# A change to a kernel

A Trainium2 kernel in Tile. Each change is traced through the code before it is run; then its result is given, and at the end why.

## The inputs

From the reference program:

~~~python
D_MODEL = 1024
BATCH = 1
SEQ = 256
DEPTH = 2
CHUNK = 64
HEAD_DIM = 64
ROT_DIM = HEAD_DIM // 4
ROPE_THETA = 500000.0
N_HEADS_A = 6
N_HEADS_B = 5
N_HEADS_C = 5
WIDTH_A = N_HEADS_A * HEAD_DIM
WIDTH_B = N_HEADS_B * HEAD_DIM
WIDTH_C = N_HEADS_C * HEAD_DIM
MIX_WIDTH = WIDTH_A + WIDTH_B + WIDTH_C
IDX_HEADS = 8
IDX_DIM = 64
TOPK_MAX = 256
PREV_CHUNKS = 8
BAND = (PREV_CHUNKS + 1) * CHUNK
REL_CLIP = 128
Q_BLOCK = 128
N_BRANCH = 3
FFN_HIDDEN = -(-8 * D_MODEL // (3 * 256)) * 256
RMS_EPS = 1e-6
FORGET_BIAS_LO = 2.0
FORGET_BIAS_HI = 6.0
SPLIT_SIZES = (WIDTH_A, WIDTH_A, WIDTH_A, IDX_HEADS * IDX_DIM, IDX_DIM, IDX_HEADS,
               3 * WIDTH_B, 3 * WIDTH_C, N_HEADS_C, N_BRANCH * D_MODEL)
IN_WIDTH = sum(SPLIT_SIZES)
kernel_name = 'hybrid_gated_streaming_encoder'
_drawn_inputs = setup_inputs
def setup_inputs(seed: int = 0) -> dict:
    key = jax.random.key(seed)
    ks = jax.random.split(key, 16)
    f32 = jnp.float32
    D = D_MODEL
    nrm = jax.random.normal
    x = nrm(ks[0], (BATCH, SEQ, D), f32)
    c = nrm(ks[1], (BATCH, D), f32)
    offset = jax.random.randint(ks[2], (BATCH, 1), 0, 4096, dtype=jnp.int32)
    positions = offset + jnp.arange(SEQ, dtype=jnp.int32)[None, :]
    ada_w = 0.5 * D ** -0.5 * nrm(ks[3], (DEPTH, D, 6 * D), f32)
    ada_b = 0.01 * nrm(ks[4], (DEPTH, 6 * D), f32)
    norm1_g = 1.0 + 0.05 * nrm(ks[5], (DEPTH, D), f32)
    w_in = D ** -0.5 * nrm(ks[6], (DEPTH, D, IN_WIDTH), f32)
    f_off = sum(SPLIT_SIZES[:8])
    forget_b = jax.random.uniform(ks[7], (DEPTH, N_HEADS_C), f32, FORGET_BIAS_LO, FORGET_BIAS_HI)
    b_in = (0.01 * nrm(ks[8], (DEPTH, IN_WIDTH), f32)).at[:, f_off:f_off + N_HEADS_C].add(forget_b)
    rel_bias = 0.5 * nrm(ks[9], (DEPTH, N_HEADS_B, 2 * REL_CLIP + 1), f32)
    w_branch = WIDTH_B ** -0.5 * nrm(ks[10], (DEPTH, MIX_WIDTH, D), f32)
    w_out = D ** -0.5 * nrm(ks[11], (DEPTH, D, D), f32)
    norm2_g = 1.0 + 0.05 * nrm(ks[12], (DEPTH, D), f32)
    w_ffn_in = D ** -0.5 * nrm(ks[13], (DEPTH, D, 2 * FFN_HIDDEN), f32)
    w_ffn_out = FFN_HIDDEN ** -0.5 * nrm(ks[14], (DEPTH, FFN_HIDDEN, D), f32)
    final_g = 1.0 + 0.05 * nrm(ks[15], (D,), f32)
    return {'x': x, 'c': c, 'positions': positions, 'ada_w': ada_w, 'ada_b': ada_b,
            'norm1_g': norm1_g, 'w_in': w_in, 'b_in': b_in, 'rel_bias': rel_bias,
            'w_branch': w_branch, 'w_out': w_out, 'norm2_g': norm2_g,
            'w_ffn_in': w_ffn_in, 'w_ffn_out': w_ffn_out, 'final_g': final_g}
def setup_inputs(seed=0):
    import zlib
    import numpy as np
    out = dict(_drawn_inputs(seed))
    spreads = {}
    factors = {'ada_b': 3.546, 'norm1_g': 3.352, 'rel_bias': 2.782}
    for name, (base, spread) in spreads.items():
        noise = np.random.default_rng([zlib.crc32(name.encode()), seed]).standard_normal(out[name].shape)
        drawn = base * np.exp(spread * noise) if base else spread * noise
        out[name] = __import__('jax').numpy.asarray(drawn.astype(out[name].dtype))
    for name, factor in factors.items():
        out[name] = (out[name] * factor).astype(out[name].dtype)
    return out
~~~

## The kernel

This version passes the check below. Parts that the changes do not touch are left out, as marked.

~~~python
import math
from contextlib import ExitStack
import numpy as np
import concourse.bass as bass
import concourse.tile as tile
from concourse import mybir
from concourse._compat import with_exitstack
from concourse.masks import make_identity
F32 = mybir.dt.float32
F32R = mybir.dt.float32r
I32 = mybir.dt.int32
AF = mybir.ActivationFunctionType
OP = mybir.AluOpType
PSUM = bass.MemoryType.PSUM
P = 128
D = 1024
S = 256
T = 2
DEPTH = 2
KT = D // P
HD = 64
FFN = 2816
FKT = FFN // P
W_A, W_BC = 384, 320
H_A, H_BC = 6, 5
IN_WIDTH = 6733
EPS = 1e-6
TOPK = 64
ROT, HALF = 16, 8
MASKED = -1e30
NOT_ADMITTED = -3.0e38
TAKEN = -3.3e38
O_QA, O_KA, O_VA, O_QI, O_KI = 0, 384, 768, 1152, 1664
O_B, O_C, O_F, O_G = 1736, 2696, 3656, 3661
IN_BLOCKS = [
# ... lines 36 to 39 left out
FFN_BLOCKS = [(o, min(512, FFN - o)) for o in range(0, FFN, 512)]
FFN_OUT_UNITS = [(k0, 4, cb) for k0 in range(0, FKT - 6, 4) for cb in range(2)] + [
    (k0, n, cb) for cb in range(2) for k0, n in ((FKT - 6, 4), (FKT - 2, 2))]
ADA_ORDER = ["sc1", "sh1", "g1", "sc2", "sh2", "g2"]
ADA_COL = {"sh1": 0, "sc1": 1, "g1": 2, "sh2": 3, "sc2": 4, "g2": 5}
BRANCH_ROWS = [(0, W_A), (W_A, W_BC), (W_A + W_BC, W_BC)]
def _in_offsets():
    off, out = 0, []
    for _, _, w in IN_BLOCKS:
        out.append(off)
        off += D * w
    return out, off
IN_OFF, IN_SIZE = _in_offsets()
@with_exitstack
def hybrid_encoder(ctx: ExitStack, tc: tile.TileContext, a):
    nc = tc.nc
    RAW_BUFS, SPLIT_BUFS = 3, 6
    const = ctx.enter_context(tc.tile_pool(name="const", bufs=1))
    mods = ctx.enter_context(tc.tile_pool(name="mods", bufs=2))
    rows = ctx.enter_context(tc.tile_pool(name="rows", bufs=1))
    rawp = ctx.enter_context(tc.tile_pool(name="rawp", bufs=RAW_BUFS))
    splitp = ctx.enter_context(tc.tile_pool(name="splitp", bufs=SPLIT_BUFS))
    work = ctx.enter_context(tc.tile_pool(name="work", bufs=2))
    small = ctx.enter_context(tc.tile_pool(name="small", bufs=4))
    psum = ctx.enter_context(tc.tile_pool(name="psum", bufs=1, space=PSUM))
    ctx.enter_context(tc.manual_schedule())
    def ps_gemm(w):
        return psum.tile([P, 512], F32, tag="g", name="ps_g", bufs=4)[:, :w]
    def ps_x():
        return psum.tile([P, 512], F32, tag="x", name="ps_x", bufs=4)
    def flat(src, off, dims):
        return bass.AP(tensor=src.tensor, offset=src.offset + off, ap=dims)
    plan = []
    st_load, st_item, st_piece = [0], [0], [0]
    raws, ready = {}, []
    pieces_out, pieces_done = [0], [0]
    def emit_load(i):
        it = plan[i]
        if it[0] == "w":
            _, src, off, nk, w = it
        else:
            _, l, name, cb, kg = it
            src, nk, w = a["ada_w"], 4, 512
            off = ((l * 6 + ADA_ORDER.index(name)) * 2 + cb) * 2 * P * 2048 + kg * P * 2048
        raw = rawp.tile([P, 4 * 512], F32, tag="raw", name="raw")
        nc.sync.dma_start(raw[:, :nk * w], flat(src, off, [[nk * w, P], [1, nk * w]]))
        raws[i] = raw
    def pump(limit=99):
        while st_load[0] < len(plan) and st_load[0] < st_item[0] + RAW_BUFS:
            emit_load(st_load[0])
            st_load[0] += 1
        while limit > 0 and st_item[0] < len(plan) and pieces_out[0] - pieces_done[0] < SPLIT_BUFS:
            i = st_item[0]
            it = plan[i]
            limit -= 1
            if it[0] == "w":
                _, src, off, nk, w = it
                k = st_piece[0]
                n = min(2, nk - k)
                hi = splitp.tile([P, 2 * 512], F32R, tag="whi", name="whi")[:, :n * w]
                lo = splitp.tile([P, 2 * 512], F32R, tag="wlo", name="wlo")[:, :n * w]
                r = raws[i][:, k * w:(k + n) * w]
                nc.scalar.activation(hi, r, AF.Copy)
                nc.vector.tensor_sub(lo, r, hi.bitcast(F32))
                ready.append((hi.rearrange("p (k w) -> p k w", w=w), lo.rearrange("p (k w) -> p k w", w=w), n))
                pieces_out[0] += 1
                st_piece[0] = k + n
                if st_piece[0] < nk:
                    continue
                st_piece[0] = 0
            else:
                ada_mac(*it[1:], raws[i])
            del raws[i]
            st_item[0] += 1
            while st_load[0] < len(plan) and st_load[0] < st_item[0] + RAW_BUFS:
                emit_load(st_load[0])
                st_load[0] += 1
    def get():
        while not ready:
            pump(1)
        return ready.pop(0)
    def done(n=1):
        pieces_done[0] += n
        pump()
    WINDOW = 2
    queue, active = [], []
    def tick():
        while len(active) < WINDOW and queue and not (queue[0] is None and active):
            g = queue.pop(0)
            if g is not None:
                active.append(g)
        for g in list(active):
            try:
                next(g)
            except StopIteration:
                active.remove(g)
    urgent = []
    def beat():
        for g in list(urgent):
            try:
                next(g)
            except StopIteration:
                urgent.remove(g)
        tick()
    def drain(flag=None):
        while (queue or active or urgent) if flag is None else not flag():
            beat()
    cond = const.tile([P, KT], F32, name="cond")
    nc.gpsimd.dma_start(cond, a["cT"])
    x_sb = []
    for t in range(T):
        xt = const.tile([P, D], F32, name=f"x{t}")
        nc.gpsimd.dma_start(xt, a["x"][t * P:(t + 1) * P, :])
        x_sb.append(xt)
    adab = const.tile([P, DEPTH, 6, KT], F32, name="adab")
    nc.gpsimd.dma_start(adab, a["ada_bT"])
    ngain = const.tile([P, DEPTH, 2, KT], F32, name="ngain")
    nc.gpsimd.dma_start(ngain, a["norm_gT"])
    posi = const.tile([P, T], I32, name="posi")
    nc.gpsimd.dma_start(posi, a["posT"])
    nc.scalar.activation(cond, cond, AF.Silu)
    ident = const.tile([P, P], F32, name="ident")
    make_identity(nc, ident)
    ones = const.tile([P, P], F32, name="ones")
    nc.vector.memset(ones, 1.0)
    neghalf = const.tile([P, 1], F32, name="neghalf")
    nc.vector.memset(neghalf, -0.5)
    tri = const.tile([P, P], F32, name="tri")
    causal = const.tile([P, 384], F32, name="causal")
    halfpi = const.tile([P, 1], F32, name="halfpi")
    cc = const.tile([P, T, ROT], F32, name="cc")
    sn = const.tile([P, T, HALF], F32, name="sn")
    nsn = const.tile([P, T, HALF], F32, name="nsn")
    def more_constants():
        nc.vector.memset(halfpi, math.pi / 2)
        nc.gpsimd.affine_select(out=tri, in_=ones, compare_op=OP.is_ge, fill=0.0, base=0,
                                pattern=[[1, P]], channel_multiplier=-1)
        nc.vector.memset(causal, 0.0)
        for o in (0, 256):
            nc.gpsimd.affine_select(out=causal[:, o:o + P], in_=causal[:, o:o + P], compare_op=OP.is_ge,
                                    fill=-MASKED, base=0, pattern=[[-1, P]], channel_multiplier=1)
    def rope_tables():
        inv = small.tile([P, HALF], F32, name="inv", bufs=1)
# ... lines 183 to 185 left out
        posf = small.tile([P, T], F32, name="posf", bufs=1)
        nc.vector.tensor_copy(posf, posi)
        r = small.tile([P, T, HALF], F32, name="ang", bufs=1)
# ... lines 189 to 191 left out
        k = small.tile([P, T, HALF], F32, name="kk", bufs=1)
        kh = small.tile([P, T, HALF], F32, name="kh", bufs=1)
# ... lines 194 to 199 left out
        for i in range(4):
            part = rest if i == 3 else math.floor(rest / 2.0 ** e) * 2.0 ** e
            rest -= part
            e -= 12
# ... lines 204 to 210 left out
        nc.vector.tensor_scalar(nsn, sn, -1.0, None, op0=OP.mult)
    def mm3(ps, lh, ll, wh, wl, start, stop):
        nc.tensor.matmul(ps, lh, wh, start=start, stop=False)
        nc.tensor.matmul(ps, lh, wl, start=False, stop=False)
        nc.tensor.matmul(ps, ll, wh, start=False, stop=stop)
    hT = [const.tile([P, T, KT, P], F32R, name=f"hT{i}") for i in range(2)]
    def evac_split(ps, hi, lo):
        nc.scalar.activation(hi, ps, AF.Copy)
        nc.vector.tensor_sub(lo, ps, hi.bitcast(F32))
    def part(i, t, g):
        return hT[i][:, t, g * 4:g * 4 + 4, :].rearrange("p k q -> p (k q)")
    mod, acc = {}, {}
    def ada_mac(l, name, cb, kg, r):
        if kg == 0:
            acc[0] = work.tile([P, 512], F32, tag="acc", name="acc")
        ac = acc[0]
        for k in range(4):
            s = cond[:, kg * 4 + k:kg * 4 + k + 1]
            wk = r[:, k * 512:(k + 1) * 512]
            if kg == 0 and k == 0:
                nc.vector.tensor_scalar(ac, wk, s, None, op0=OP.mult)
            else:
                nc.vector.scalar_tensor_tensor(ac, wk, s, ac, op0=OP.mult, op1=OP.add)
        if kg == 1:
            urgent.append(ada_sum(l, name, cb, ac))
    def ada_sum(l, name, cb, ac):
        yield
        if cb == 0:
            mod[l, name] = mods.tile([P, KT], F32, tag="m" + name, name="m" + name)
        m = mod[l, name][:, cb * 4:cb * 4 + 4]
        ps = ps_x()
        for j in range(4):
            nc.tensor.matmul(ps[:, j:j + 1], ac[:, j * P:(j + 1) * P], ones[:, 0:1], start=True, stop=True)
        nc.vector.tensor_add(m, ps[:, :4], adab[:, l, ADA_COL[name], cb * 4:cb * 4 + 4])
        if name[:2] == "sc":
            which = int(name[2]) - 1
            nc.vector.scalar_tensor_tensor(m, m, 1.0, ngain[:, l, which, cb * 4:cb * 4 + 4],
                                           op0=OP.add, op1=OP.mult)
        if name[0] != "g":
            return
        yield
        if cb == 0:
            mod[l, name + "row"] = rows.tile([P, D], F32, tag="grow", name="grow")
        ps = ps_x()
        for j in range(4):
            nc.tensor.transpose(ps[:, j * P:(j + 1) * P], m[:, j:j + 1].to_broadcast([P, P]), ident)
        nc.scalar.copy(mod[l, name + "row"][:, cb * 512:(cb + 1) * 512], ps)
    class Norm:
        def __init__(self, t, l=None, which=None):
            self.t, self.l, self.which = t, l, which
            self.sq = small.tile([P, 2], F32, name="sq")
            self.xn = work.tile([P, D], F32, tag="xn", name="xn")
        def square(self, cb):
            cs = slice(cb * 512, (cb + 1) * 512)
            nc.scalar.activation(self.xn[:, cs], x_sb[self.t][:, cs], AF.Square, accum_out=self.sq[:, cb:cb + 1])
        def rstd(self):
            v = small.tile([P, 1], F32, name="var")
            nc.gpsimd.tensor_tensor(v, self.sq[:, 0:1], self.sq[:, 1:2], op=OP.add)
            nc.gpsimd.tensor_scalar(v, v, 1.0 / D, EPS, op0=OP.mult, op1=OP.add)
            self.rs = small.tile([P, 1], F32, name="rs")
            nc.gpsimd.tensor_tensor(self.rs, v, neghalf, op=OP.pow)
        def scale(self):
            nc.vector.tensor_scalar(self.xn, x_sb[self.t], self.rs, None, op0=OP.mult)
        def transpose(self, g):
            ps = ps_x()
            for j in range(4):
                kt = g * 4 + j
                nc.tensor.transpose(ps[:, j * P:(j + 1) * P], self.xn[:, kt * P:(kt + 1) * P], ident)
            return ps
        def modulate(self, g, ps):
            sc, sh = mod[self.l, f"sc{self.which}"], mod[self.l, f"sh{self.which}"]
            h = work.tile([P, 512], F32, tag="h32", name="h32")
            for j in range(4):
                kt = g * 4 + j
                js = slice(j * P, (j + 1) * P)
                if j % 2:
                    nc.scalar.activation(h[:, js], ps[:, js], AF.Identity, bias=sh[:, kt:kt + 1],
                                         scale=sc[:, kt:kt + 1])
                else:
                    nc.vector.tensor_scalar(h[:, js], ps[:, js], sc[:, kt:kt + 1], sh[:, kt:kt + 1],
                                            op0=OP.mult, op1=OP.add)
# ... lines 292 to 294 left out
    def piece_mm(ps, t, kt0, pc, last, act=hT, beats=True):
        wh, wl, n = pc
        for k in range(n):
            kt = kt0 + k
            for tt in ((0, 1) if t is None else (t,)):
                mm3(ps[tt], act[0][:, tt, kt, :], act[1][:, tt, kt, :], wh[:, k], wl[:, k],
                    start=(kt == 0), stop=(kt == last))
            if beats:
                beat()
    def block(w):
        ps = [ps_gemm(w) for _ in range(T)]
        for p in range(4):
            piece_mm(ps, None, 2 * p, get(), KT - 1)
            done()
        return ps
    def residual(l, name, t, cb, ps):
        g = mod[l, name + "row"][:, cb * 512:(cb + 1) * 512]
        xs = x_sb[t][:, cb * 512:(cb + 1) * 512]
        tmp = work.tile([P, 512], F32, tag="tmp", name="tmp")
        nc.vector.tensor_mul(tmp, ps, g)
        nc.vector.tensor_add(xs, xs, tmp)
    def closing(l, name, pso, pcs, k0, last, act, norms, first_w):
        n = sum(pc[2] for pc in pcs[0])
        def run(t, cb, mid=None):
            kt = k0
            for i, pc in enumerate(pcs[cb]):
                piece_mm({t: pso[t, cb]}, t, kt, pc, last, act)
                kt += pc[2]
                if mid is not None and i == 0:
                    mid()
        run(0, 0)
        residual(l, name, 0, 0, pso[0, 0])
        norms[0].square(0)
        run(0, 1)
        residual(l, name, 0, 1, pso[0, 1])
        norms[0].square(1)
        norms[0].rstd()
        norms[0].scale()
        run(1, 0)
        done(len(pcs[0]))
        residual(l, name, 1, 0, pso[1, 0])
        norms[1].square(0)
        if first_w is None:
            norms[0].finish()
            run(1, 1)
            done(len(pcs[1]))
            residual(l, name, 1, 1, pso[1, 1])
            norms[1].square(1)
            norms[1].rstd()
            norms[1].finish()
            return None
        def mid():
            for g in range(2):
                norms[0].modulate(g, norms[0].transpose(g))
        run(1, 1, mid)
        done(len(pcs[1]))
        residual(l, name, 1, 1, pso[1, 1])
        norms[1].square(1)
        norms[1].rstd()
        norms[1].scale()
        ps = [ps_gemm(first_w) for _ in range(T)]
        held = []
        for p in range(4):
            held.append(get())
            piece_mm(ps, 0, 2 * p, held[p], KT - 1, beats=False)
            if p == 2:
                for g in range(2):
                    norms[1].modulate(g, norms[1].transpose(g))
        for p in range(4):
            piece_mm(ps, 1, 2 * p, held[p], KT - 1)
            done()
        return ps
    def mixer(l, ap, first):
        st = {}
        y = [work.tile([P, D], F32, tag="xn", name=f"y{t}") for t in range(T)]
        def bias_row(c0, w):
            b = work.tile([P, 512], F32, tag="brow", name="bias")[:, :w]
            nc.gpsimd.dma_start(b, flat(a["b_in"], l * IN_WIDTH + c0, [[0, P], [1, w]]))
            return b
        def rope(view, t):
            H = view.shape[1]
            xr = view[:, :, 0:ROT]
            ta = ap.tile([P, 8, ROT], F32, tag="ra", name="ra")[:, :H]
            tb = ap.tile([P, 8, ROT], F32, tag="rb", name="rb")[:, :H]
            def bc(v):
                return v[:, None, :].to_broadcast([P, H, v.shape[1]])
            nc.gpsimd.tensor_tensor(ta, xr, bc(cc[:, t]), op=OP.mult)
            nc.gpsimd.tensor_tensor(tb[:, :, :HALF], xr[:, :, HALF:], bc(nsn[:, t]), op=OP.mult)
            nc.gpsimd.tensor_tensor(tb[:, :, HALF:], xr[:, :, :HALF], bc(sn[:, t]), op=OP.mult)
            nc.gpsimd.tensor_tensor(xr, ta, tb, op=OP.add)
        def to_pairs(src, width, dst, scale):
            n = -(-width // P)
            for p0 in range(0, n, 2):
                m = min(2, n - p0)
                ps = ps_x()
                for j in range(m):
                    c = (p0 + j) * P
                    w = min(P, width - c)
                    for t in range(T):
                        nc.tensor.transpose(ps[:w, j * S + t * P:j * S + (t + 1) * P], src[t][:, c:c + w], ident)
                full = [j for j in range(m) if (p0 + j + 1) * P <= width]
                if full:
                    f = len(full)
                    nc.scalar.activation(dst[:, p0:p0 + f, :].rearrange("p a b -> p (a b)"), ps[:, :f * S],
                                         AF.Copy, scale=scale)
                if len(full) < m:
                    w = width - (p0 + m - 1) * P
                    nc.scalar.activation(dst[:w, p0 + m - 1, :], ps[:w, (m - 1) * S:m * S], AF.Copy, scale=scale)
                yield
        def biased(ps, w, b):
            out = []
            for t in range(T):
                pr = ap.tile([P, 512], F32, tag="pr", name="pr", bufs=4)
                nc.vector.tensor_add(pr[:, :w], ps[t], b)
                out.append(pr)
            return out
        def heads(v, H):
            return v.rearrange("p (h d) -> p h d", d=HD)
        def evac(name, w, ps, b):
            if name == "qi":
                pr = biased(ps, w, b)
                for t in range(T):
                    rope(heads(pr[t][:, :512], 8), t)
                yield
                yield
                yield
                st["qi"] = ap.tile([P, 5, S], F32, tag="qiW", name="qiT", bufs=1)[:, :4]
                yield from to_pairs(pr, 512, st["qi"], 1.0)
            elif name == "kwq":
                pr = biased(ps, w, b)
                kk, qb = [], []
                st["wi"] = ap.tile([P, T, 8], F32, name="wi", bufs=1)
                for t in range(T):
                    rope(heads(pr[t][:, :HD], 1), t)
                    k2 = ap.tile([P, P], F32, tag="k2", name="k2")
                    nc.gpsimd.tensor_copy(k2[:, :HD], pr[t][:, :HD])
                    nc.gpsimd.tensor_copy(k2[:, HD:], pr[t][:, :HD])
                    kk.append(k2)
                    nc.vector.tensor_scalar(st["wi"][:, t], pr[t][:, HD:HD + 8], 8 ** -0.5 * 64 ** -0.5, None,
                                            op0=OP.mult)
                    qb.append(pr[t][:, 72:72 + W_BC])
                yield
                st["qb"] = ap.tile([P, 3, S], F32, tag="qT", name="qT")
                yield from to_pairs(qb, W_BC, st["qb"], 0.125)
                yield
                st["ki"] = ap.tile([P, 1, S], F32, name="kiT", bufs=1)
                yield from to_pairs(kk, P, st["ki"], 1.0)
            elif name in ("qa", "ka", "kb", "qc", "kc"):
                pr = biased(ps, w, b)
                yield
                if name[1] == "a":
                    for t in range(T):
                        rope(heads(pr[t][:, :W_A], H_A), t)
                    yield
                    yield
                    yield
                dst = ap.tile([P, 3, S], F32, tag=name[0] + "T", name=name[0] + "T")
                yield from to_pairs(pr, w, dst, 0.125 if name[0] == "q" else 1.0)
                st[name] = dst
            elif name in ("va", "vb", "vf"):
                v = ap.tile([P, T, w], F32, name="v_" + name, bufs=1)
                for t in range(T):
                    nc.vector.tensor_add(v[:, t], ps[t], b)
                st[name] = v
            else:
                g = []
                for t in range(T):
                    gt = ap.tile([P, 512], F32, tag="gate", name="gate", bufs=5)
                    nc.vector.tensor_add(gt, ps[t], b)
                    g.append(gt)
                yield
                for t in range(T):
                    nc.scalar.activation(g[t], g[t], AF.Tanh, scale=0.5)
                st[name] = g
        def scores(q, k, h):
            j, r = h // 2, slice((h % 2) * HD, (h % 2) * HD + HD)
            jk = j if k.shape[1] > 1 else 0
            ps = ps_x()
            nc.tensor.matmul(ps[:, 0:P], q[r, j, 0:P], k[r, jk, 0:P], start=True, stop=True)
            nc.tensor.matmul(ps[:, P:3 * P], q[r, j, P:S], k[r, jk, :], start=True, stop=True)
            return ps
        REG = [slice(0, P), slice(P, 3 * P)]
        def idx_head(h):
            if h == 0:
                st["sc"] = ap.tile([P, 384], F32, name="sc", bufs=1)
            sc = st["sc"]
            ps = scores(st["qi"], st["ki"], h)
            re = ap.tile([P, 384], F32, tag="re", name="re")
            nc.scalar.activation(re, ps[:, :384], AF.Relu)
            yield
            for t in range(T):
                w = st["wi"][:, t, h:h + 1]
                if h == 0:
                    nc.vector.tensor_scalar(sc[:, REG[t]], re[:, REG[t]], w, None, op0=OP.mult)
                else:
                    nc.vector.scalar_tensor_tensor(sc[:, REG[t]], re[:, REG[t]], w, sc[:, REG[t]],
                                                   op0=OP.mult, op1=OP.add)
        def topk(t):
            sc = st["sc"]
            if t == 0:
                st["ma"] = ap.tile([P, 384], F32, name="ma", bufs=1)
                nc.gpsimd.memset(sc[0:HD, HD:P], NOT_ADMITTED)
                nc.gpsimd.memset(sc[0:HD, P + 192:P + 256], NOT_ADMITTED)
                yield
            for i in range(TOPK // 8):
                m8 = small.tile([P, 8], F32, name="m8")
                nc.vector.max(out=m8, in_=sc[:, REG[t]])
                nc.vector.match_replace(out=sc[:, REG[t]], in_to_replace=m8, in_values=sc[:, REG[t]],
                                        imm_value=TAKEN)
                if i % 2:
                    yield
            nc.vector.tensor_scalar(st["ma"][:, REG[t]], sc[:, REG[t]], (NOT_ADMITTED + TAKEN) / 2, MASKED,
                                    op0=OP.is_gt, op1=OP.mult)
        def load_rel():
            st["rel"] = ap.tile([P, H_BC, S], F32, tag="qiW", name="relW", bufs=1)
            nc.gpsimd.dma_start(st["rel"], flat(a["relW"], l * P * H_BC * S, [[H_BC * S, P], [1, H_BC * S]]))
            nc.gpsimd.memset(st["rel"][0:HD, :, 192:256], MASKED)
            return
            yield
        def forget():
            f = ap.tile([P, T, H_BC], F32, name="fl", bufs=1)
            nc.vector.tensor_copy(f, st["vf"][:, :, W_BC:W_BC + H_BC])
            ab = ap.tile([P, T, H_BC], F32, name="fa", bufs=1)
            nc.vector.scalar_tensor_tensor(ab, f, -1.0, f, op0=OP.mult, op1=OP.max)
            nc.scalar.activation(ab, ab, AF.Exp, scale=-1.0)
            nc.scalar.activation(ab, ab, AF.Ln, bias=1.0)
            yield
            yield
            nc.vector.scalar_tensor_tensor(f, f, 0.0, ab, op0=OP.min, op1=OP.subtract)
            yield
            ps = ps_x()
            nc.tensor.matmul(ps[:, 0:H_BC], tri, f[:, 0], start=True, stop=True)
            nc.tensor.matmul(ps[:, 8:8 + H_BC], ones, f[:, 0], start=True, stop=False)
            nc.tensor.matmul(ps[:, 8:8 + H_BC], tri, f[:, 1], start=False, stop=True)
            F = ap.tile([P, T, H_BC], F32, name="F", bufs=1)
            nc.vector.tensor_copy(F, ps[:, 0:16].rearrange("p (t h) -> p t h", t=T)[:, :, :H_BC])
            st["F"] = F
            yield
        def forget_bias(h):
            F = st["F"]
            ps = ps_x()
            for t in range(T):
                nc.tensor.transpose(ps[:, t * P:(t + 1) * P], F[:, t, h:h + 1].to_broadcast([P, P]), ident)
            b = ap.tile([P, 384], F32, tag="cb", name="cb")
            nc.vector.scalar_tensor_tensor(b[:, REG[0]], ps[:, 0:P], F[:, 0, h:h + 1], causal[:, REG[0]],
                                           op0=OP.subtract, op1=OP.add)
            nc.vector.scalar_tensor_tensor(b[:, REG[1]], ps[:, 0:S], F[:, 1, h:h + 1], causal[:, REG[1]],
                                           op0=OP.subtract, op1=OP.add)
            return b
        def head(br, h):
            q, k = st["q" + "abc"[br]], st["k" + "abc"[br]]
# ... lines 546 to 548 left out
            elif br == 1:
                bias = [st["rel"][:, h, P:S], st["rel"][:, h, :]]
            else:
                b = forget_bias(h)
                bias = [b[:, REG[0]], b[:, REG[1]]]
            if h == 0:
                st["o"] = ap.tile([P, T, W_A], F32, tag="o", name="o", bufs=1)
            o = st["o"]
            ps = scores(q, k, h)
            lg = ap.tile([P, 384], F32, tag="lg", name="lg")
            mx = small.tile([P, T], F32, name="mx")
            sm = small.tile([P, T], F32, name="sm")
            for t in range(T):
                nc.vector.tensor_tensor_reduce(out=lg[:, REG[t]], in0=ps[:, REG[t]], in1=bias[t], scale=1.0,
                                               scalar=-3.0e38, op0=OP.subtract if br == 2 else OP.add, op1=OP.max,
                                               accum_out=mx[:, t:t + 1])
            nc.vector.tensor_scalar(mx, mx, -1.0, None, op0=OP.mult)
            for t in range(T):
                nc.scalar.activation(lg[:, REG[t]], lg[:, REG[t]], AF.Exp, bias=mx[:, t:t + 1],
                                     accum_out=sm[:, t:t + 1])
            yield
            yield
            pt = ps_x()
            for i in range(3):
                nc.tensor.transpose(pt[:, i * P:(i + 1) * P], lg[:, i * P:(i + 1) * P], ident)
            pT = ap.tile([P, 384], F32, tag="pT", name="pT")
            nc.scalar.copy(pT, pt[:, :384])
            nc.vector.reciprocal(sm, sm)
            yield
            vs = slice(h * HD, (h + 1) * HD)
            nc.tensor.matmul(pt[:, 384:448], pT[:, 0:P], v[:, 0, vs], start=True, stop=True)
            nc.tensor.matmul(pt[:, 448:512], pT[:, P:2 * P], v[:, 0, vs], start=True, stop=False)
            nc.tensor.matmul(pt[:, 448:512], pT[:, 2 * P:], v[:, 1, vs], start=False, stop=True)
            nc.vector.tensor_mul(o[:, :, vs], pt[:, 384:512].rearrange("p (t d) -> p t d", t=T),
                                 sm[:, :, None].to_broadcast([P, T, HD]))
        def finish(br):
            yield
            o = st["o"]
            width = W_A if br == 0 else W_BC
            oh = ap.tile([P, 3, S], F32R, tag="oh", name="oh")
            ol = ap.tile([P, 3, S], F32R, tag="ol", name="ol")
            for c in range(3):
                w = min(P, width - c * P)
                ps = ps_x()
                for t in range(T):
                    nc.tensor.transpose(ps[:w, t * P:(t + 1) * P], o[:, t, c * P:c * P + w], ident)
                evac_split(ps[:w, :S], oh[:w, c], ol[:w, c])
                yield
            st["oT", br] = (oh, ol)
        def branch(br, cb):
            oh, ol = st["oT", br]
            width = W_A if br == 0 else W_BC
            cs = slice(cb * 512, (cb + 1) * 512)
            g = st[f"g{br * 2 + cb}"]
            ps = [ps_gemm(512) for _ in range(T)]
            pcs = [get(), get()]
            for t in range(T):
                for c in range(3):
                    wh, wl, _ = pcs[c // 2]
                    w = min(P, width - c * P)
                    mm3(ps[t], oh[:w, c, t * P:(t + 1) * P], ol[:w, c, t * P:(t + 1) * P],
                        wh[:w, c % 2], wl[:w, c % 2], start=(c == 0), stop=(c == 2))
                if br == 0:
                    nc.vector.scalar_tensor_tensor(y[t][:, cs], g[t], 1.0, ps[t], op0=OP.add, op1=OP.mult)
                else:
                    nc.vector.scalar_tensor_tensor(g[t], g[t], 1.0, ps[t], op0=OP.add, op1=OP.mult)
                    nc.vector.tensor_add(y[t][:, cs], y[t][:, cs], g[t])
                beat()
            done(2)
        def y_T(cb, t):
            ps = ps_x()
            for j in range(4):
                c = (cb * 4 + j) * P
                nc.tensor.transpose(ps[:, j * P:(j + 1) * P], y[t][:, c:c + P], ident)
            half = work.tile([P, 512], F32, tag="h32", name="h32")
            nc.vector.tensor_scalar(half, ps, 0.5, None, op0=OP.mult)
            hi, lo = part(0, t, cb), part(1, t, cb)
            nc.scalar.activation(hi, half, AF.Copy)
            nc.vector.tensor_sub(lo, half, hi.bitcast(F32))
        at = {
            1: [None] + [(idx_head, h) for h in range(8)] + [None, (topk, 0), (topk, 1)],
            4: [None, (load_rel,)] + [(head, 0, h) for h in range(6)] + [None, (finish, 0)],
            6: [None] + [(head, 1, h) for h in range(5)] + [None, (finish, 1)],
            9: [None, (forget,), None] + [(head, 2, h) for h in range(5)] + [None, (finish, 2)],
        }
        bias = {0: bias_row(IN_BLOCKS[0][1], IN_BLOCKS[0][2])}
        def later(f, args):
            yield from f(*args)
        def settled():
            return not urgent
        for i, (name, c0, w) in enumerate(IN_BLOCKS):
            if i + 1 < len(IN_BLOCKS):
                bias[i + 1] = bias_row(IN_BLOCKS[i + 1][1], IN_BLOCKS[i + 1][2])
            ps = first.pop(0) if first else block(w)
            e = evac(name, w, ps, bias.pop(i))
            next(e, None)
            urgent.append(e)
            if i in at:
                queue.append(wait_for(list(urgent)))
                queue.extend(None if q is None else later(q[0], q[1:]) for q in at[i])
            if name in ("g1", "g3"):
                br = int(name[1]) // 2
# ... lines 651 to 654 left out
        for cb in range(2):
# ... lines 656 to 661 left out
        for kg in range(2):
            for cb in range(2):
                for p in range(2):
                    pc = get()
                    if kg == 1:
                        pcs[cb].append(pc)
                        continue
                    if p == 0:
# ... lines 670 to 676 left out
        norms = [Norm(t, l, 2) for t in range(T)]
        return closing(l, "g1", pso, pcs, 4, KT - 1, hT, norms, FFN_BLOCKS[0][1])
    def wait_for(gens):
        while any(g in urgent for g in gens):
            yield
    def ffn(l, fp, first, next_w, norms_of):
        aT = [fp.tile([P, T, FKT, P], F32R, name=f"aT{i}", bufs=1) for i in range(2)]
        def act(c0, w, psg, psu, sg):
            for t in range(T):
                nc.vector.tensor_mul(sg[t], sg[t], psu[t])
            yield
            k0 = c0 // P
            for t in range(T):
                pt = ps_x()
                for j in range(w // P):
                    nc.tensor.transpose(pt[:, j * P:(j + 1) * P], sg[t][:, j * P:(j + 1) * P], ident)
                evac_split(pt[:, :w], aT[0][:, t, k0:k0 + w // P, :].rearrange("p k q -> p (k q)"),
                           aT[1][:, t, k0:k0 + w // P, :].rearrange("p k q -> p (k q)"))
                yield
        for c0, w in FFN_BLOCKS:
            ps = first.pop(0) if first else block(w)
            sg = []
            for t in range(T):
                g = fp.tile([P, 512], F32, tag="sg", name="sg", bufs=4)[:, :w]
                nc.scalar.activation(g, ps[t], AF.Silu)
                sg.append(g)
            psu = block(w)
            e = act(c0, w, ps, psu, sg)
            next(e)
            urgent.append(e)
        pso = {}
        pcs = {0: [], 1: []}
        for k0, nk, cb in FFN_OUT_UNITS:
            for p in range(0, nk, 2):
                pc = get()
                if k0 >= FKT - 6:
                    pcs[cb].append(pc)
                    continue
                if k0 == 0 and p == 0:
                    pso[0, cb], pso[1, cb] = ps_gemm(512), ps_gemm(512)
                piece_mm({t: pso[t, cb] for t in range(T)}, None, k0 + p, pc, FKT - 1, aT)
                done()
        drain()
        return closing(l, "g2", pso, pcs, FKT - 6, FKT - 1, aT, norms_of(), next_w)
    def ada_items(l, names):
        return [("ada", l, n, cb, kg) for n in names for cb in range(2) for kg in range(2)]
    def mix(ws, adas, skip):
        out, n = [], len(ws)
        todo = list(adas)
        for i, w in enumerate(ws):
            out.append(w)
            want = len(adas) * (i + 1 - skip) // max(1, n - 2 * skip)
            while todo and len(adas) - len(todo) < want:
                out.append(todo.pop(0))
        return out + todo
    def in_unit(l, i, kg):
        w = IN_BLOCKS[i][2]
        return ("w", a["w_in"], l * IN_SIZE + IN_OFF[i] + kg * P * 4 * w, 4, w)
    def mixer_units(l):
        ws = []
        for i, (name, _, w) in enumerate(IN_BLOCKS):
            ws += [in_unit(l, i, kg) for kg in range(2)]
            brs = [int(name[1]) // 2] if name in ("g1", "g3", "g5") else []
            ws += [("w", a["w_branch"], ((l * 3 + br) * 2 + cb) * P * 1536, 3, 512) for br in brs for cb in range(2)]
        ws += [("w", a["w_out"], (l * 4 + cb * 2 + kg) * P * 2048, 4, 512) for kg in range(2) for cb in range(2)]
        return ws
    def ffn_units(l):
        ws, off = [], l * 2 * D * FFN
        for _, w in FFN_BLOCKS:
            for _ in range(2):
                ws += [("w", a["w_ffn_in"], off + kg * P * 4 * w, 4, w) for kg in range(2)]
                off += D * w
        off = l * FFN * D
        for k0, nk, cb in FFN_OUT_UNITS:
            ws.append(("w", a["w_ffn_out"], off + k0 * P * D + cb * nk * P * 512, nk, 512))
        return ws
    start = [("ada", 0, n, cb, kg) for cb in range(2) for n in ("sc1", "sh1") for kg in range(2)]
    ws = mixer_units(0)
# ... lines 755 to 760 left out
        def finish(self):
            for cb in range(2):
                cs = slice(cb * 512, (cb + 1) * 512)
                nc.vector.scalar_tensor_tensor(self.xn[:, cs], x_sb[self.t][:, cs], self.rs, gain[:, cs],
                                               op0=OP.mult, op1=OP.mult)
                nc.sync.dma_start(a["out"][self.t * P:(self.t + 1) * P, cs], self.xn[:, cs])
        def scale(self):
            pass
# ... lines 769 to 771 left out
        for cb in range(2):
# ... lines 773 to 779 left out
    for t in range(T):
        norms[t].modulate(0, xps[t, 0])
    first = [[ps_gemm(IN_BLOCKS[i][2]) for _ in range(T)] for i in range(2)]
    pump(4)
    pump(4)
    for i in range(2):
        for p in range(2):
            piece_mm(first[i], None, 2 * p, get(), KT - 1, beats=False)
    xps = {(t, 1): norms[t].transpose(1) for t in range(T)}
    drain()
# ... lines 790 to 793 left out
    for i in range(2):
        for p in range(2):
            piece_mm(first[i], None, 4 + 2 * p, get(), KT - 1)
            done()
    for l in range(DEPTH):
        with tc.tile_pool(name=f"mix{l}", bufs=2) as ap:
            ps = mixer(l, ap, first)
        first = [ps]
        last = l + 1 == DEPTH
        with tc.tile_pool(name=f"ffn{l}", bufs=2) as fp:
            if last:
                gain = fp.tile([P, D], F32, name="gain", bufs=1)
                nc.gpsimd.dma_start(gain, flat(a["final_g"], 0, [[0, P], [1, D]]))
                ffn(l, fp, first, None, lambda: [Final(t) for t in range(T)])
            else:
                ps = ffn(l, fp, first, IN_BLOCKS[0][2], lambda: [Norm(t, l + 1, 1) for t in range(T)])
                first = [ps]
def _blocks(w, cols):
    out = []
    for c0, n in cols:
        b = w[:, c0:c0 + n].reshape(-1, P, n)
        for k0 in range(0, b.shape[0], 4):
            out.append(b[k0:k0 + 4].transpose(1, 0, 2).ravel())
    return np.concatenate(out)
# ... lines 818 to 854 left out
def kernel(**inputs):
    import concourse.bacc as bacc
    from concourse.bass_utils import run_bass_kernel_spmd
    arrays = _layout(inputs)
    nc = bacc.Bacc("TRN2", target_bir_lowering=False, num_devices=1)
    aps = {k: nc.dram_tensor(f"in_{k}_dram", v.shape, mybir.dt.from_np(v.dtype), kind="ExternalInput").ap()
           for k, v in arrays.items()}
    aps["out"] = nc.dram_tensor("out_0_dram", (S, D), F32, kind="ExternalOutput").ap()
    with tile.TileContext(nc) as tc:
        hybrid_encoder(tc, aps)
    r = run_bass_kernel_spmd(nc, [{f"in_{k}_dram": v for k, v in arrays.items()}], core_ids=[0])
    return r.results[0]["out_0_dram"].reshape(1, S, D)
~~~

## The check

Each version is built for the chip and then run in the instruction-level simulator with its race detector on. The run must end, and the outputs must be finite and agree with the reference within bounds. A version can fail by a data race, a semaphore race, a deadlock, NaN or inf, wrong values, a read of memory that it has not written, or a refusal by the build. The simulator fills memory that was never written with NaN and refuses most reads of bytes that still belong to an earlier tile. Tile gives a tile its slot at its first write; tiles of one tag take their slots in the order in which the code first writes them, while other ready work may be reordered; a deadlock over slots is found when the kernel is built. The race detector takes semaphore waits and drains, with what follows from them, as order. Queue order serves between TensorE's matmuls and transposes, except in the row-tile case below; on another engine it does not order a compute instruction's write after an earlier compute instruction's read, whatever the distance. It also counts as data races, when nothing orders them, two engines on one PSUM bank and 32-partition quadrant, reads included; two matmuls from different row tiles of one tiling mode into one bank and quadrant; and two Pool instructions in which different Q7 cores both read or both write the same 16 partitions, the cores being counted from each operand's start partition. A wait on an engine's compute instruction covers its earlier compute instructions. Most reads of SBUF or PSUM bytes last written under another tensor's name are refused, padding included.

## Change 1, to the kernel above

~~~diff
--- before.py
+++ after.py
@@ -121,29 +121,29 @@
     def done(n=1):
         pieces_done[0] += n
         pump()
-    WINDOW = 2
-    queue, active = [], []
-    def tick():
+    WINDOW = 3
+    clock = [0.0]
+    queue, active, urgent = [], [], []
+    def advance(gens):
+        for e in list(gens):
+            if clock[0] >= e[1]:
+                try:
+                    e[1] = clock[0] + next(e[0])
+                except StopIteration:
+                    gens.remove(e)
+    def beat(ns):
+        clock[0] += ns
+        advance(urgent)
         while len(active) < WINDOW and queue and not (queue[0] is None and active):
             g = queue.pop(0)
             if g is not None:
-                active.append(g)
-        for g in list(active):
-            try:
-                next(g)
-            except StopIteration:
-                active.remove(g)
-    urgent = []
-    def beat():
-        for g in list(urgent):
-            try:
-                next(g)
-            except StopIteration:
-                urgent.remove(g)
-        tick()
+                active.append([g, clock[0]])
+        advance(active)
+    def spawn(g, first=0.0):
+        urgent.append([g, clock[0] + first])
     def drain(flag=None):
         while (queue or active or urgent) if flag is None else not flag():
-            beat()
+            beat(1000.0)
     cond = const.tile([P, KT], F32, name="cond")
     nc.gpsimd.dma_start(cond, a["cT"])
     x_sb = []
@@ -232,9 +232,8 @@
             else:
                 nc.vector.scalar_tensor_tensor(ac, wk, s, ac, op0=OP.mult, op1=OP.add)
         if kg == 1:
-            urgent.append(ada_sum(l, name, cb, ac))
+            spawn(ada_sum(l, name, cb, ac), 3000)
     def ada_sum(l, name, cb, ac):
-        yield
         if cb == 0:
             mod[l, name] = mods.tile([P, KT], F32, tag="m" + name, name="m" + name)
         m = mod[l, name][:, cb * 4:cb * 4 + 4]
@@ -248,7 +247,7 @@
                                            op0=OP.add, op1=OP.mult)
         if name[0] != "g":
             return
-        yield
+        yield 2500
         if cb == 0:
             mod[l, name + "row"] = rows.tile([P, D], F32, tag="grow", name="grow")
         ps = ps_x()
@@ -300,7 +299,7 @@
                 mm3(ps[tt], act[0][:, tt, kt, :], act[1][:, tt, kt, :], wh[:, k], wl[:, k],
                     start=(kt == 0), stop=(kt == last))
             if beats:
-                beat()
+                beat((3 if t is not None else 6) * wh.shape[2] * 0.42)
     def block(w):
         ps = [ps_gemm(w) for _ in range(T)]
         for p in range(4):
@@ -400,7 +399,7 @@
                 if len(full) < m:
                     w = width - (p0 + m - 1) * P
                     nc.scalar.activation(dst[:w, p0 + m - 1, :], ps[:w, (m - 1) * S:m * S], AF.Copy, scale=scale)
-                yield
+                yield 1000
         def biased(ps, w, b):
             out = []
             for t in range(T):
@@ -415,9 +414,7 @@
                 pr = biased(ps, w, b)
                 for t in range(T):
                     rope(heads(pr[t][:, :512], 8), t)
-                yield
-                yield
-                yield
+                yield 6000
                 st["qi"] = ap.tile([P, 5, S], F32, tag="qiW", name="qiT", bufs=1)[:, :4]
                 yield from to_pairs(pr, 512, st["qi"], 1.0)
             elif name == "kwq":
@@ -433,21 +430,20 @@
                     nc.vector.tensor_scalar(st["wi"][:, t], pr[t][:, HD:HD + 8], 8 ** -0.5 * 64 ** -0.5, None,
                                             op0=OP.mult)
                     qb.append(pr[t][:, 72:72 + W_BC])
-                yield
+                yield 4000
                 st["qb"] = ap.tile([P, 3, S], F32, tag="qT", name="qT")
                 yield from to_pairs(qb, W_BC, st["qb"], 0.125)
-                yield
+                yield 2000
                 st["ki"] = ap.tile([P, 1, S], F32, name="kiT", bufs=1)
                 yield from to_pairs(kk, P, st["ki"], 1.0)
             elif name in ("qa", "ka", "kb", "qc", "kc"):
                 pr = biased(ps, w, b)
-                yield
                 if name[1] == "a":
                     for t in range(T):
                         rope(heads(pr[t][:, :W_A], H_A), t)
-                    yield
-                    yield
-                    yield
+                    yield 6000
+                else:
+                    yield 3500
                 dst = ap.tile([P, 3, S], F32, tag=name[0] + "T", name=name[0] + "T")
                 yield from to_pairs(pr, w, dst, 0.125 if name[0] == "q" else 1.0)
                 st[name] = dst
@@ -462,7 +458,7 @@
                     gt = ap.tile([P, 512], F32, tag="gate", name="gate", bufs=5)
                     nc.vector.tensor_add(gt, ps[t], b)
                     g.append(gt)
-                yield
+                yield 3000
                 for t in range(T):
                     nc.scalar.activation(g[t], g[t], AF.Tanh, scale=0.5)
                 st[name] = g
@@ -481,7 +477,7 @@
             ps = scores(st["qi"], st["ki"], h)
             re = ap.tile([P, 384], F32, tag="re", name="re")
             nc.scalar.activation(re, ps[:, :384], AF.Relu)
-            yield
+            yield 2000
             for t in range(T):
                 w = st["wi"][:, t, h:h + 1]
                 if h == 0:
@@ -495,22 +491,21 @@
                 st["ma"] = ap.tile([P, 384], F32, name="ma", bufs=1)
                 nc.gpsimd.memset(sc[0:HD, HD:P], NOT_ADMITTED)
                 nc.gpsimd.memset(sc[0:HD, P + 192:P + 256], NOT_ADMITTED)
-                yield
+                yield 1500
             for i in range(TOPK // 8):
                 m8 = small.tile([P, 8], F32, name="m8")
                 nc.vector.max(out=m8, in_=sc[:, REG[t]])
                 nc.vector.match_replace(out=sc[:, REG[t]], in_to_replace=m8, in_values=sc[:, REG[t]],
                                         imm_value=TAKEN)
                 if i % 2:
-                    yield
+                    yield 1500
             nc.vector.tensor_scalar(st["ma"][:, REG[t]], sc[:, REG[t]], (NOT_ADMITTED + TAKEN) / 2, MASKED,
                                     op0=OP.is_gt, op1=OP.mult)
         def load_rel():
             st["rel"] = ap.tile([P, H_BC, S], F32, tag="qiW", name="relW", bufs=1)
             nc.gpsimd.dma_start(st["rel"], flat(a["relW"], l * P * H_BC * S, [[H_BC * S, P], [1, H_BC * S]]))
             nc.gpsimd.memset(st["rel"][0:HD, :, 192:256], MASKED)
-            return
-            yield
+            yield 0
         def forget():
             f = ap.tile([P, T, H_BC], F32, name="fl", bufs=1)
             nc.vector.tensor_copy(f, st["vf"][:, :, W_BC:W_BC + H_BC])
@@ -518,10 +513,9 @@
             nc.vector.scalar_tensor_tensor(ab, f, -1.0, f, op0=OP.mult, op1=OP.max)
             nc.scalar.activation(ab, ab, AF.Exp, scale=-1.0)
             nc.scalar.activation(ab, ab, AF.Ln, bias=1.0)
-            yield
-            yield
+            yield 6000
             nc.vector.scalar_tensor_tensor(f, f, 0.0, ab, op0=OP.min, op1=OP.subtract)
-            yield
+            yield 3000
             ps = ps_x()
             nc.tensor.matmul(ps[:, 0:H_BC], tri, f[:, 0], start=True, stop=True)
             nc.tensor.matmul(ps[:, 8:8 + H_BC], ones, f[:, 0], start=True, stop=False)
@@ -529,7 +523,7 @@
             F = ap.tile([P, T, H_BC], F32, name="F", bufs=1)
             nc.vector.tensor_copy(F, ps[:, 0:16].rearrange("p (t h) -> p t h", t=T)[:, :, :H_BC])
             st["F"] = F
-            yield
+            yield 3000
         def forget_bias(h):
             F = st["F"]
             ps = ps_x()
@@ -566,15 +560,14 @@
             for t in range(T):
                 nc.scalar.activation(lg[:, REG[t]], lg[:, REG[t]], AF.Exp, bias=mx[:, t:t + 1],
                                      accum_out=sm[:, t:t + 1])
-            yield
-            yield
+            yield 4000
             pt = ps_x()
             for i in range(3):
                 nc.tensor.transpose(pt[:, i * P:(i + 1) * P], lg[:, i * P:(i + 1) * P], ident)
             pT = ap.tile([P, 384], F32, tag="pT", name="pT")
             nc.scalar.copy(pT, pt[:, :384])
             nc.vector.reciprocal(sm, sm)
-            yield
+            yield 2500
             vs = slice(h * HD, (h + 1) * HD)
             nc.tensor.matmul(pt[:, 384:448], pT[:, 0:P], v[:, 0, vs], start=True, stop=True)
             nc.tensor.matmul(pt[:, 448:512], pT[:, P:2 * P], v[:, 0, vs], start=True, stop=False)
@@ -582,7 +575,7 @@
             nc.vector.tensor_mul(o[:, :, vs], pt[:, 384:512].rearrange("p (t d) -> p t d", t=T),
                                  sm[:, :, None].to_broadcast([P, T, HD]))
         def finish(br):
-            yield
+            yield 2500
             o = st["o"]
             width = W_A if br == 0 else W_BC
             oh = ap.tile([P, 3, S], F32R, tag="oh", name="oh")
@@ -593,7 +586,7 @@
                 for t in range(T):
                     nc.tensor.transpose(ps[:w, t * P:(t + 1) * P], o[:, t, c * P:c * P + w], ident)
                 evac_split(ps[:w, :S], oh[:w, c], ol[:w, c])
-                yield
+                yield 500
             st["oT", br] = (oh, ol)
         def branch(br, cb):
             oh, ol = st["oT", br]
@@ -613,7 +606,7 @@
                 else:
                     nc.vector.scalar_tensor_tensor(g[t], g[t], 1.0, ps[t], op0=OP.add, op1=OP.mult)
                     nc.vector.tensor_add(y[t][:, cs], y[t][:, cs], g[t])
-                beat()
+                beat(9 * 215)
             done(2)
         def y_T(cb, t):
             ps = ps_x()
@@ -641,10 +634,11 @@
                 bias[i + 1] = bias_row(IN_BLOCKS[i + 1][1], IN_BLOCKS[i + 1][2])
             ps = first.pop(0) if first else block(w)
             e = evac(name, w, ps, bias.pop(i))
-            next(e, None)
-            urgent.append(e)
+            d = next(e, None)
+            if d is not None:
+                spawn(e, d)
             if i in at:
-                queue.append(wait_for(list(urgent)))
+                queue.append(wait_for([u[0] for u in urgent]))
                 queue.extend(None if q is None else later(q[0], q[1:]) for q in at[i])
             if name in ("g1", "g3"):
                 br = int(name[1]) // 2
@@ -677,14 +671,14 @@
         norms = [Norm(t, l, 2) for t in range(T)]
         return closing(l, "g1", pso, pcs, 4, KT - 1, hT, norms, FFN_BLOCKS[0][1])
     def wait_for(gens):
-        while any(g in urgent for g in gens):
-            yield
+        while any(g is u[0] for g in gens for u in urgent):
+            yield 0
     def ffn(l, fp, first, next_w, norms_of):
         aT = [fp.tile([P, T, FKT, P], F32R, name=f"aT{i}", bufs=1) for i in range(2)]
         def act(c0, w, psg, psu, sg):
             for t in range(T):
                 nc.vector.tensor_mul(sg[t], sg[t], psu[t])
-            yield
+            yield 4000
             k0 = c0 // P
             for t in range(T):
                 pt = ps_x()
@@ -692,7 +686,7 @@
                     nc.tensor.transpose(pt[:, j * P:(j + 1) * P], sg[t][:, j * P:(j + 1) * P], ident)
                 evac_split(pt[:, :w], aT[0][:, t, k0:k0 + w // P, :].rearrange("p k q -> p (k q)"),
                            aT[1][:, t, k0:k0 + w // P, :].rearrange("p k q -> p (k q)"))
-                yield
+                yield 1000
         for c0, w in FFN_BLOCKS:
             ps = first.pop(0) if first else block(w)
             sg = []
@@ -702,8 +696,7 @@
                 sg.append(g)
             psu = block(w)
             e = act(c0, w, ps, psu, sg)
-            next(e)
-            urgent.append(e)
+            spawn(e, next(e))
         pso = {}
         pcs = {0: [], 1: []}
         for k0, nk, cb in FFN_OUT_UNITS:
~~~

### Trace

1. The diff, hunk by hunk.
 - Scheduler core: `WINDOW` goes from 2 to 3. `clock`, `advance`, `beat(ns)` and `spawn` are new, and each generator carries a due time. `drain` beats with 1000.0.
 - `ada_mac`/`ada_sum`: the first yield becomes `spawn(..., 3000)` and the second becomes `yield 2500`. They touch tags `x`, `m*` and `grow`.
 - `piece_mm`: `beat((3 or 6) * wh.shape[2] * 0.42)`.
 - `to_pairs`, `evac`: delays of 1000 to 6000; tags `x`, `pr`, `qT`, `kT`, `qiW`, `gate`.
 - `idx_head`: `yield 2000`; tags `x`, `re`.
 - `topk`, `load_rel`, `forget`: delays; `sc`, `ma`, `m8`, `qiW`, `fl`, `F`.
 - `head`: 4000 and 2500; tags `lg`, `pT`, `x`, `mx`, `sm`, `cb`.
 - `finish`, `branch`, `mixer` loop, `wait_for`, `ffn.act`: delays and list forms. No shape or buffer count changes.

2. List handling. `urgent` now holds `[g, due]`. `wait_for` gets `[u[0] for u in urgent]` and tests `g is u[0]`, which matches. `settled` tests `not urgent`, which still works. `advance` iterates over a copy and removes the list object from `gens`. Removal compares by equality, and the generator objects inside differ, so the right entry goes.

3. None values. Could `clock[0] + next(e[0])` meet a None? The printed generators yield numbers: `to_pairs` 1000, `topk` 1500, `load_rel` 0, `finish` 2500 and 500, `wait_for` 0, `act` 4000 and 1000. `later` forwards them. The `va/vb/vf` arm never yields, so `next(e, None)` gives None and `spawn` is skipped. Before `act`, `spawn(e, next(e))` evaluates to 4000. This closes.

4. Beat units. `wh` is `(p k w)`, so `shape[2]` is w. With w = 512 and both t, 6*512*0.42 = 1290; with one t, 645. The clock only grows, so `drain` ends if every generator ends. `piece_mm` in `block` beats twice per piece, and `done()` then calls `pump()`.

5. Names in `st`. Could an `idx_head` start before `st["qi"]` or `st["ki"]` exists? The queue has `wait_for`, then `None`, and `None` is popped only when `active` is empty. `wait_for` ends only when the captured evacuations have left `urgent`. Both keys are set by then. `sc` is made by h = 0, which stands first in `active`. `topk(0)` creates `ma` and issues both memsets before `topk(1)` runs in the same beat. These close.

6. Same-beat starts in `at[1]`. After the `None`, the loop `while len(active) < WINDOW` appends `idx_head` 0, 1 and 2 in one beat, each with due equal to the clock. `advance(active)` runs the first part of all three. Each issues `ps = scores(...)`, tag `x` with 4 slots, and `re = ap.tile([P, 384], F32, tag="re", name="re")` followed by the Relu on ScalarE. Pool `mix{l}` has `bufs=2` and the `re` call gives no bufs of its own, so `re` has 2 slots. With the old window of 2, h = 2 began only after a predecessor had ended, so two were enough.

7. Who frees `re` slot 0? The readers are the `tensor_scalar` calls of h = 0 on VectorE, after `yield 2000`. They come at least two beats later, since a beat is at most 1290. The Relu of h = 2 is the third first write of tag `re`, and it must wait for those reads. In code order the reads come later. A later reader on another engine is not by itself a cycle, so the instructions between have to be checked.

8. Between beat B and beat B+2 inside a block. If B falls at k = 0 of a piece, then k = 1 and `done()` stand before the next k = 0. If B falls at k = 1, `done()` follows it directly. So one `done()` always lies between. It lowers pieces outstanding below 6, and `pump()` issues a piece: `nc.scalar.activation(hi, r, AF.Copy)` and `nc.vector.tensor_sub(lo, r, hi.bitcast(F32))`. An `ada` item ahead in the plan is worked off first, and the loop goes on to a piece.

9. The queues then read:
 - ScalarE: Relu h0, Relu h1, Relu h2 (needs `re` slot 0), Copy to `hi`.
 - VectorE: `tensor_sub` (needs that `hi`), then the `sc` updates of h0 (which free `re` slot 0).

 The Trainium skill's PSUM page states that the ScalarE and VectorE queues are strict FIFO. Relu h2 waits for the `sc` update of h0. That update stands behind `tensor_sub`, which waits for `hi`, which stands behind Relu h2. That is a closed cycle. `ctx.enter_context(tc.manual_schedule())` indicates that written order is kept. If the builder could lift the `hi` copy over the blocked Relu, the cycle would open; that is the one uncertainty.

10. Does the piece's raw load or slot matter? `whi` has 6 slots and the piece just finished frees one through TensorE, which does not alter the cycle. Could all `pump` calls be idle there? `at[1]` is queued after block 1 of `IN_BLOCKS`, and many input blocks, branch, out and FFN units remain in `plan`. Pieces do get issued. The block widths are left out, but `ps_gemm` allows at most 512, and smaller ones only make more beats fit between the two parts.

11. Heads, same question. `at[6]` starts heads 0, 1 and 2 of branch 1 in one beat. `lg` has 2 slots. The third `tensor_tensor_reduce` waits for head 0's transposes, 4000 later on TensorE. TensorE in between uses pieces, mostly split in advance, so this alone may pass. At the next step all three run `pt = ps_x()` and write `pT`, also 2 slots. The third `nc.scalar.copy(pT, ...)` waits for head 0's last matmuls, 2500 later. Three `pt` tiles hold 3 of 4 `x` slots, and an evacuation needing two more `x` tiles, drained on the blocked ScalarE, would also stick. This is a second, conditional cycle.

12. `at[4]`. `load_rel` takes one of the three places, so head 0 and head 1 start together and head 2 starts two beats later. With 1290 per beat, head 0's transposes come at 5160 while the third `lg` is written at 2580. Again a later reader frees an earlier writer's slot. `pT` of head 2 comes at 7740, after heads 0 and 1 have run their last parts in that beat, so it holds.

13. Other tags. `m8`, `mx` and `sm` have 4 slots, and at most three heads or two `topk` are alive. `o` has 1 slot; `finish` stands behind a `None` on both sides of the next branch. `pr` has 4 slots with two per evacuation, and the longest delay, 6000 plus `to_pairs`, ends within about one to two blocks. No race appears, because Tile derives the waits from accesses; no unwritten read was found either. Space does not grow.

14. Weighing. The `re` cycle of steps 6 to 9 occurs in the first mixer, on every schedule that keeps written order per engine, and it precedes the head cases. A slot wait that cannot be met is found when the kernel is built. The forecast is a deadlock over the two `re` slots, with the remaining chance resting on the builder moving independent work past the blocked Relu.

Verdict before the run: it deadlocks (chance of passing: 20 in 100).

### Result

The version deadlocked.

~~~text
DeadlockException: Deadlock detected!
Tile raw_741 (needed by I-742, InstDMACopy from kernel.py::85) is waiting for a slot of tag 'raw' (without tag= or offset=, a tile's tag is its name) of pool 'rawp' (bufs=3); all of that tag's slots are held by raw_567, raw_619, raw_684.
Tile re_729 (needed by I-730, InstActivation from kernel.py::479) is waiting for a slot of tag 're' (without tag= or offset=, a tile's tag is its name) of pool 'mix0' (bufs=2); all of that tag's slots are held by re_719, re_724.
Tile ps_x_812 (needed by I-813, InstMatmult from kernel.py::469) is waiting for a slot of tag 'x' of pool 'psum' (bufs=4); all of that tag's slots are held by ps_x_726, ps_x_769, ps_x_802, ps_x_807.
If the tiles on a line above must be live at the same time, raise bufs= for their tag or give some of them another tag.
  line 856, in kernel: with tile.TileContext(nc) as tc:
~~~

## Trying a fix

Steps 6 to 9 found it: `re_729` is the third live `re`, behind `re_719` and `re_724`; `raw` and `x` are caught behind it. `WINDOW = 3` needs three slots. Step 11's `lg` and `pT` have the same shortfall; `re` can share `lg`'s slots, as its phase ends first.

~~~diff
--- before.py
+++ after.py
@@ -476,5 +476,5 @@
             sc = st["sc"]
             ps = scores(st["qi"], st["ki"], h)
-            re = ap.tile([P, 384], F32, tag="re", name="re")
+            re = ap.tile([P, 384], F32, tag="lg", name="re", bufs=3)
             nc.scalar.activation(re, ps[:, :384], AF.Relu)
             yield 2000
@@ -550,5 +550,5 @@
             o = st["o"]
             ps = scores(q, k, h)
-            lg = ap.tile([P, 384], F32, tag="lg", name="lg")
+            lg = ap.tile([P, 384], F32, tag="lg", name="lg", bufs=3)
             mx = small.tile([P, T], F32, name="mx")
             sm = small.tile([P, T], F32, name="sm")
@@ -565,5 +565,5 @@
             for i in range(3):
                 nc.tensor.transpose(pt[:, i * P:(i + 1) * P], lg[:, i * P:(i + 1) * P], ident)
-            pT = ap.tile([P, 384], F32, tag="pT", name="pT")
+            pT = ap.tile([P, 384], F32, tag="pT", name="pT", bufs=3)
             nc.scalar.copy(pT, pt[:, :384])
             nc.vector.reciprocal(sm, sm)
~~~

At most three generators are active, so three slots let a fourth first write follow the code that frees one. `re`, `lg` and `pT` held six slots of 1536 bytes; `lg` and `pT` now hold six, so the space total stays. Three `pt` tiles leave one `x` slot, which every other user empties in its own step. The risk left is the later schedule of `qT`, `kT` and `gate`, whose order rests partly on left-out lines. Chance of passing: 77 in 100.

The patched version passed the check.

The run confirms the forecast for the check; the patched version was not run on a chip. The patch cures the fault and keeps `WINDOW = 3`. No run tested `lg` or `pT` alone. The forecast's "every other user empties in its own step" is false: the `xps` tiles of `transpose(1)` stay held across a `drain()`, though before any head. `qT`, `kT` and `gate` were judged partly from left-out lines.

## Why change 1 failed

A slot is free for the next tile of its tag only after the last reads of a tile that holds it. Under `manual_schedule()` each engine likely keeps written order, so those reads must not stand behind work that the waiting write blocks. The message shows the slots held; the ring itself is read from the code. Before the change `WINDOW = 2` admitted a third `idx_head` only after an earlier one had ended, its reads already written.

On a chip. The build stops while the instructions are being ordered, so no program exists and nothing reaches a chip.

The trace in hindsight. The forecast of a deadlock was right, and by the right cause. Step 7 is too wide where it says "a beat is at most 1290": that bounds the beats of `piece_mm`, while `branch` beats by `9 * 215`, which is 1935. Both are below 2000, so its two beats stand. Step 12 holds for beats of 1290: `load_rel` ends in the beat at 1290, after that beat's appends, so head 2 starts at 2580, is due at 6580 and writes `pT` at 7740, where heads 0 and 1 stand ahead of it in `active` and run their last parts first. The result bears out step 9: no reordering opened the cycle. Step 11's second cycle was never run by itself, since the patched version widens `lg` and `pT` together with the cure for `re`.

To carry over. When a change raises the number of generators in flight under a manual schedule, count for each tag how many tiles can be first written before the reads that free the first, and compare with that tag's bufs; then see whether work written between them shares the blocked engines.
